# A change to a kernel

A Trainium2 kernel in Tile for eight cores. Each change is traced through the code before it is run; then its result is given, and at the end why.

## The inputs

From the reference program:

~~~python
D_MODEL = 1024
BATCH = 1
SEQ = 128
DEPTH = 2
DEC_BATCH = 1
DEC_SEQ = 512
PAST_LEN = 128
GRID_W = 64
N_HEADS = 8
N_KV = 2
HEAD_DIM = 64
GROUP = N_HEADS // N_KV
ATT_W = N_HEADS * HEAD_DIM
KV_W = N_KV * HEAD_DIM
WINDOW = 128
BLOCK = 128
ROPE_BASE = 10000.0
CONV_W = D_MODEL // 4
CONV_K = 31
POOL_W = D_MODEL // 4
POOL_SIZES = (2, 4, 8, 16)
N_POOL_G = 4
POOL_G = POOL_W // N_POOL_G
SC_W = D_MODEL // 4
SC_K = 3
N_BRANCH = 4
D_FF = 4 * D_MODEL
EPS = 1e-6
NEG = -1e30
SPLIT_SIZES = (CONV_W, CONV_W, POOL_W, SC_W, SC_W, SC_W, ATT_W, KV_W, KV_W, N_BRANCH * D_MODEL)
IN_W = 2 * CONV_W + POOL_W + 3 * SC_W + ATT_W + 2 * KV_W + N_BRANCH * D_MODEL
kernel_name = "hybrid_diffusion_parallel_mixer_step"
_drawn_inputs = setup_float32
def setup_float32(seed: int = 0) -> dict:
    key = jax.random.key(0)
    ks = jax.random.split(key, 32)
    f32 = jnp.float32
    def nrm(i, shape, scale=1.0):
        return jax.random.normal(ks[i], shape, f32) * scale
    L = DEPTH
    return {
        'x_prompt': nrm(0, (BATCH, SEQ, D_MODEL)),
        'x_sample': nrm(1, (DEC_BATCH, DEC_SEQ, D_MODEL)),
        'cache_k': nrm(2, (DEC_BATCH, DEPTH, PAST_LEN, N_KV, HEAD_DIM)),
        'cache_v': nrm(3, (DEC_BATCH, DEPTH, PAST_LEN, N_KV, HEAD_DIM)),
        'c': nrm(4, (DEC_BATCH, D_MODEL)),
        'c_ctx': nrm(5, (D_MODEL,)),
        'w_ada': nrm(6, (L, D_MODEL, 6 * D_MODEL), 0.5 * D_MODEL ** -0.5),
        'b_ada': nrm(7, (L, 6 * D_MODEL), 0.02),
        'g_pre_mix': 1.0 + nrm(8, (L, D_MODEL), 0.05),
        'g_post_mix': 1.0 + nrm(9, (L, D_MODEL), 0.05),
        'g_pre_ffn': 1.0 + nrm(10, (L, D_MODEL), 0.05),
        'g_post_ffn': 1.0 + nrm(11, (L, D_MODEL), 0.05),
        'w_in': nrm(12, (L, D_MODEL, IN_W), D_MODEL ** -0.5),
        'w_conv_a': nrm(13, (L, CONV_K, CONV_W), CONV_K ** -0.5),
        'b_conv_a': nrm(14, (L, CONV_W), 0.02),
        'ln_g_a': 1.0 + nrm(15, (L, CONV_W), 0.05),
        'ln_b_a': nrm(16, (L, CONV_W), 0.02),
        'w_a_out': nrm(17, (L, CONV_W, D_MODEL), CONV_W ** -0.5),
        'w_pool': nrm(18, (L, N_POOL_G, POOL_G, POOL_G), POOL_G ** -0.5),
        'pool_scale': 1.0 + nrm(19, (L, POOL_W), 0.1),
        'w_b_out': nrm(20, (L, POOL_W, D_MODEL), POOL_W ** -0.5),
        'w_sc': nrm(21, (L, SC_K, SC_W), SC_K ** -0.5),
        'w_c_out': nrm(22, (L, SC_W, D_MODEL), SC_W ** -0.5),
        'sink': nrm(23, (L, N_HEADS), 0.5),
        'w_d_out': nrm(24, (L, ATT_W, D_MODEL), ATT_W ** -0.5),
        'w_o': nrm(25, (L, D_MODEL, D_MODEL), D_MODEL ** -0.5),
        'w_ff1': nrm(26, (L, D_MODEL, D_FF), D_MODEL ** -0.5),
        'w_ff2': nrm(27, (L, D_FF, D_MODEL), D_FF ** -0.5),
    }
def setup_float32(seed=0):
    import zlib
    import numpy as np
    out = dict(_drawn_inputs(seed))
    spreads = {}
    factors = {'cache_k': 5.216,
     'cache_v': 4.347,
     'g_post_ffn': 3.008,
     'b_conv_a': 8.0,
     'ln_g_a': 18.434,
     'ln_b_a': 45.789,
     'sink': 53.39,
     'g_post_mix': 2.72,
     'pool_scale': 7.659}
    for name, (base, spread) in spreads.items():
        noise = np.random.default_rng([zlib.crc32(name.encode()), seed]).standard_normal(out[name].shape)
        drawn = base * np.exp(spread * noise) if base else spread * noise
        out[name] = __import__('jax').numpy.asarray(drawn.astype(out[name].dtype))
    for name, factor in factors.items():
        out[name] = (out[name] * factor).astype(out[name].dtype)
    return out
def setup_inputs():
    return {k: jnp.asarray(v).astype(jnp.bfloat16) for k, v in setup_float32(0).items()}
~~~

## The kernel

This version passes the check below. Parts that the changes do not touch are left out, as marked.

~~~python
import numpy as np
import ml_dtypes
import concourse.bass as bass
from concourse import mybir
BF = mybir.dt.bfloat16
F32 = mybir.dt.float32
I32 = mybir.dt.int32
ALU = mybir.AluOpType
ACTF = mybir.ActivationFunctionType
AX = mybir.AxisListType
G8 = [list(range(8))]
EPS = 1e-6
L = 2
C8 = ("core_a", "core_b", "hbm")
def input_shard_spec():
    return {
        "x_prompt": (None, C8, None),
        "x_sample": (None, C8, None),
        "c": (None, C8),
        "c_ctx": (C8,),
        "w_ada": (None, C8, None),
        "sink": (None, C8),
        "w_ff1": (None, None, C8),
        "w_ff2": (None, C8, None),
    }
def _tables():
# ... lines 27 to 54 left out
    for r in range(8):
        for h in range(2):
            half = sizes[2 * h + r // 4] // 2
            for c in range(16):
# ... lines 59 to 65 left out
                corr[r, ch] = 2.0 * half / cnt
    return main.astype(ml_dtypes.bfloat16), taps, corr
NX = 32
NT = {"X": NX, "Y": 80 - NX}
CH = {"X": (0, NX, ((0, NX, 0),)), "Y": (NX, 80, ((NX, 64, 0), (64, 80, 1)))}
US, PS_, ZS = 544, 528, 514
def kernel(tc, ins, outs):
# ... lines 73 to 78 left out
    V, A, PE, PL, SP = nc.vector, nc.scalar, nc.tensor, nc.gpsimd, nc.sync
    SEQ = {"S": (512, 64), "P": (128, 16)}
    TO = {"S": 0, "P": 64}
    import contextlib
    es = contextlib.ExitStack()
    with es:
        cst = es.enter_context(tc.sbuf_pool(name="cst", bufs=1))
        wp2 = es.enter_context(tc.sbuf_pool(name="wp2", bufs=3))
        wp1 = es.enter_context(tc.sbuf_pool(name="wp1", bufs=1))
        act = es.enter_context(tc.sbuf_pool(name="act", bufs=1))
        sm = es.enter_context(tc.sbuf_pool(name="sm", bufs=1))
        psum = es.enter_context(tc.psum_pool(name="psum", bufs=8))
        def ps(dt=F32):
            return psum.tile([128, 512 if dt == F32 else 1024], dt, tag="ps", name="ps")
        paced = []
        NOUT = 3
        group = {"dep": None, "on": False}
        def ld(out, in_, pace=True, q=None):
# ... lines 97 to 101 left out
            if pace:
# ... lines 103 to 107 left out
                else:
                    paced.append(inst.ins)
        def sync_dep(inst, dep):
            tc.add_manual_dep(inst, dep.name, mybir.DependencyInfo(
                mybir.DependencyClass.Sync, mybir.DependencyReason.DATA), reason="pace loads")
        @contextlib.contextmanager
        def one_load():
            group["dep"] = paced[-NOUT] if len(paced) >= NOUT else None
            group["on"] = True
            yield
            group["on"] = False
            paced.append(group["last"])
        x_tok = cst.tile([80, 1024], BF, name="x_tok")
        cond = cst.tile([128, 2], BF, name="cond")
        MC = cst.tile([128, 128 * 4 + 32 + 1024], BF, name="MC")
        rows1 = cst.tile([128, 128], BF, name="rows1")
        rows2 = cst.tile([128, 128], BF, name="rows2")
        V.memset(rows2[:], 0.0)
        I = MC[:, 0:128]
        ROT = MC[:, 128:256]
        MPREV = MC[:, 256:384]
        MNEXT = MC[:, 384:512]
        E4 = MC[:, 512:544]
        COS = MC[:, 544:1056]
        SIN = MC[:, 1056:1568]
        ada = {}
        def load_ada(l, ch, pace=True):
            w = wp2.tile([128, 2048], BF, tag="ada", name="ada")
            if pace:
                for h in range(2):
                    ld(w[:, 1024 * h:1024 * h + 1024], ins["w_ada"][l, :, ch * 2048 + 1024 * h:ch * 2048 + 1024 * h + 1024])
            else:
                ld(w[:], ins["w_ada"][l, :, ch * 2048:(ch + 1) * 2048], pace)
            ada[l, ch] = w
        warm = cst.tile([128, 1], F32, name="warm")
# ... lines 143 to 154 left out
        def load_win(l, part, pace=True, after=None):
            wv = ins["w_in"][l].rearrange("(k p) n -> p k n", p=128)
            if part == 0:
                WT = wp1.tile([128, 8, 384], BF, tag="wt", name="wt")
# ... lines 159 to 168 left out
            else:
                WG = wp1.tile([128, 8, 512], BF, tag="wg", name="wg")
# ... lines 171 to 176 left out
        tapsT = cst.tile([128, 4], F32, name="tapsT")
        sinkb = cst.tile([128, L], BF, name="sinkb")
        corr = cst.tile([64, 16], F32, name="corr")
        kcl = {l: (cst.tile([128, 64], BF, name=f"kc{l}"), cst.tile([128, 64], BF, name=f"vc{l}")) for l in range(L)}
        RW = {l: cst.tile([36, 32], BF, name=f"rw{l}") for l in range(L)}
        for l in range(L):
            V.memset(RW[l][:], 0.0)
        def small_loads():
# ... lines 185 to 188 left out
            for l in range(L):
                rw = RW[l]
                def hc(ap):
                    return ap.rearrange("i (h c) -> i h c", h=2)
                ld(hc(rw[0:31, :]), hc(ins["w_conv_a"][l])[:, :, bass.ds(pid * 16, 16)], False, PL)
                ld(hc(rw[35:36, :]), hc(ins["b_conv_a"][l:l + 1])[:, :, bass.ds(pid * 16, 16)], False, PL)
# ... lines 195 to 203 left out
        WO = {}
        def load_out(l):
            wb = wp1.tile([128, 2, 1024], BF, tag="wb", name="wb")
# ... lines 207 to 209 left out
            for h in range(2):
                t = wp1.tile([128, 128], BF, tag=f"bd{h}", name=f"bd{h}")
                V.memset(t[:], 0.0)
                bd.append(t)
            with one_load():
                for h in range(2):
                    for a in range(2):
                        ld(bd[h][64 * a:64 * a + 64, 64 * a:64 * a + 64], ins["w_pool"][l, 2 * h + a])
            wc = wp1.tile([128, 2, 1024], BF, tag="wc", name="wc")
            for h in range(2):
                ld(wc[:, h, :], ins["w_c_out"][l, 128 * h:128 * h + 128, :])
            wa = wp1.tile([128, 2, 1024], BF, tag="wa", name="wa")
            for h in range(2):
                ld(wa[:, h, :], ins["w_a_out"][l, 128 * h:128 * h + 128, :])
            wd = wp1.tile([128, 4, 1024], BF, tag="wd", name="wd")
            for R2 in range(2):
             with one_load():
              for R in range(4 * R2, 4 * R2 + 4):
                ld(wd[16 * R:16 * R + 16, :, :], ins["w_d_out"][l, 64 * R:64 * R + 64, :].rearrange("(u c) n -> c u n", c=16))
# ... lines 229 to 231 left out
            wo = wp1.tile([128, 8, 1024], BF, tag="wo", name="wo")
# ... lines 233 to 235 left out
        WF = {}
        def load_ff(l):
            f1 = wp1.tile([128, 8, 512], BF, tag="f1", name="f1")
            for hh in range(4):
                ld(f1[:, 2 * hh:2 * hh + 2, :], ins["w_ff1"][l, 256 * hh:256 * hh + 256].rearrange("(k p) n -> p k n", p=128))
            f2 = wp1.tile([128, 4, 1024], BF, tag="f2", name="f2")
            for h in range(4):
                ld(f2[:, h, :], ins["w_ff2"][l, 128 * h:128 * h + 128, :])
            WF[l] = (f1, f2)
        ones = cst.tile([128, 128], BF, name="ones")
        V.memset(ones[:], 1.0 / 1024)
        ones256 = cst.tile([128, 128], BF, name="ones256")
        V.memset(ones256[:], 1.0 / 256)
        epst = {}
        for m in (2, 8, 32):
            hi = float(np.float32(ml_dtypes.bfloat16(m * EPS)))
            t = cst.tile([128, 2, 80], BF, name=f"eps{m}")
# ... lines 253 to 255 left out
        def add_eps(ps_ap, w, m, on):
            for i in range(2):
                PE.matmul(ps_ap, on[:], epst[m][:, i, 0:w], start=False, stop=(i == 1))
        th = sm.tile([128, 2], F32, tag="th", name="th")
        A.activation(th[:], cond[:], ACTF.Tanh, scale=0.5)
        ch_ = sm.tile([128, 2], F32, tag="ch", name="ch")
        V.tensor_scalar(ch_[:], cond[:], 0.5, None, ALU.mult)
        cs = cst.tile([128, 2], BF, name="cs")
        V.scalar_tensor_tensor(cs[:], th[:], 1.0, ch_[:], ALU.add, ALU.mult)
        def bcast(out_ap, in_ap, pattern, kind, stream=None, sizes=None):
            with tc.collective(replica_groups=G8, shared_outs=[out_ap], sems=1, stream=stream) as cc:
                inc = cc.remote_dma_broadcast_einops(out_ap, in_ap, remote_sem=cc.sems[0], sizes=sizes, **{kind: pattern})
                cc.wait_inc(cc.sems[0], inc, acquire=[out_ap])
        class Block:
            def __init__(self, outs_):
                self.cm = tc.collective(replica_groups=G8, shared_outs=outs_, sems=len(outs_))
                self.cc = self.cm.__enter__()
                self.n = 0
            def send(self, out_ap, in_ap, pattern, kind, sizes=None):
                sem = self.cc.sems[self.n]
                self.n += 1
                inc = self.cc.remote_dma_broadcast_einops(out_ap, in_ap, remote_sem=sem, sizes=sizes, **{kind: pattern})
                self.cc.wait_inc(sem, inc, acquire=[out_ap])
            def close(self):
                self.cm.__exit__(None, None, None)
        MOD = {l: cst.tile([128, 48, 2], F32, name=f"mod{l}") for l in range(L)}
        MD = {}
        state = {}
        def mods(l, lo, hi, blk=None):
# ... lines 285 to 290 left out
            snd = sm.tile([128, w], F32, tag="msnd", name="msnd")
# ... lines 292 to 294 left out
            elif blk is None:
                rcv = sm.tile([128, 8, w], F32, tag="mrcv0", name="mrcv")
# ... lines 297 to 300 left out
        def mods_send(blk):
            blk.send(state[1, 0][:], state["mods1"][:], "R p f -> S p R f", "repeat")
        def mods_fin(l, lo, hi):
            rcv = state[l, lo]
            nj = 16 * (hi - lo)
            m = MOD[l][:, 16 * lo:16 * hi, :]
            V.tensor_reduce(m.rearrange("p j c -> p (j c)"), rcv[:].rearrange("p r f -> p f r"), AX.X, ALU.add)
            V.tensor_tensor(m, m, state["col1"][:, 48 * l + 16 * lo:48 * l + 16 * hi].unsqueeze(2).broadcast_to([128, nj, 2]), ALU.add)
            def g(gi):
                c = state["col1"][:, 96 + 16 * gi + 8 * l:104 + 16 * gi + 8 * l] if gi < 2 else \
                    state["col2"][:, 16 * gi - 32 + 8 * l:16 * gi - 24 + 8 * l]
                return c.unsqueeze(2).broadcast_to([128, 8, 2])
            M = MOD[l]
            for which in range(lo, hi):
                if which == 0:
                    a1 = cst.tile([128, 8, 2], F32, name=f"a1_{l}")
                    V.scalar_tensor_tensor(a1[:], M[:, 8:16, :], 1.0, g(0), ALU.add, ALU.mult)
                    MD[l, "A1"] = a1
                    MD[l, "B1"] = M[:, 0:8, :]
                elif which == 1:
                    g1 = cst.tile([128, 8, 2], F32, name=f"g1_{l}")
# ... lines 322 to 324 left out
                else:
                    a2 = cst.tile([128, 8, 2], F32, name=f"a2_{l}")
                    V.scalar_tensor_tensor(a2[:], M[:, 32:40, :], 1.0, g(2), ALU.add, ALU.mult)
                    MD[l, "A2"] = a2
                    g2 = cst.tile([128, 8, 2], F32, name=f"g2_{l}")
# ... lines 330 to 332 left out
        def rsqrt(v, w, tag, out_dt=BF, np_=128):
            yi = sm.tile([np_, w], I32, tag="ryi" + tag, name="ryi")
            V.tensor_scalar(yi[:], v.bitcast(I32), -0.5, 1597463007.0, ALU.mult, ALU.add)
            y = yi[:].bitcast(F32)
            h = sm.tile([np_, w], F32, tag="rya" + tag, name="rya")
            ro_ = sm.tile([np_, w], out_dt, tag="rout" + tag, name="rout")
            V.tensor_tensor(h[:], v, y, ALU.mult)
            V.tensor_tensor(h[:], h[:], y, ALU.mult)
            V.scalar_tensor_tensor(h[:], h[:], -10.0 / 3.0, h[:], ALU.add, ALU.mult)
            V.scalar_tensor_tensor(ro_[:], h[:], 5.0, y, ALU.add, ALU.mult)
            return ro_
        def bck(ap2d, w):
            return ap2d.unsqueeze(1).broadcast_to([128, 8, w])
        def stat(sq, w, m=8):
            pst = ps()
            for k in range(8):
                PE.matmul(pst[:, 0:w], ones[:], sq[:, k, :], start=(k == 0), stop=False)
            add_eps(pst[:, 0:w], w, m, ones)
            return pst[:, 0:w]
        def seg_op(c, out_fn, in_fn, tab, op):
            lo, hi, segs = CH[c]
            for a, b, ci in segs:
                r = V.tensor_tensor(out_fn(a, b), in_fn(a, b), tab[:, :, ci].unsqueeze(2).broadcast_to([128, 8, b - a]), op)
            return r.ins
        def hflat(t):
            return t[:].rearrange("p r k t -> p r (k t)")
        junk = act.tile([80, 1024], BF, tag="sfX0", name="junk")
        ssq = sm.tile([80, 1], F32, tag="ssq", name="ssq")
        A.activation(junk[:], x_tok[:], ACTF.Square, accum_out=ssq[:])
        v0 = sm.tile([80, 1], F32, tag="v0", name="v0")
        V.tensor_scalar(v0[:], ssq[:], 1.0 / 1024, EPS, ALU.mult, ALU.add)
        rs0 = rsqrt(v0[:], 1, "0", F32, 80)
        xrt = act.tile([80, 1024], BF, tag="sfX1", name="xrt")
# ... lines 366 to 368 left out
        col1 = cst.tile([128, 128], F32, name="col1")
# ... lines 370 to 378 left out
        x = cst.tile([128, 8, 80], F32, name="x")
        A.copy(x[:].rearrange("p k t -> p (k t)"), ptr[:, 0:640])
        mods_fin(0, 0, 1)
        H = {}
        xrv = ptx[:, 0:640].rearrange("p (k t) -> p k t", t=80)
        xr = sm.tile([128, 8, 80], BF, tag="xr", name="xr")
        hl_inst = None
        hls = {}
        for c in CH:
            lo, hi, segs = CH[c]
            seg_op(c, lambda a, b: xr[:, :, a:b], lambda a, b: xrv[:, :, a:b], MD[0, "A1"], ALU.mult)
            hl = sm.tile([128, 8, NT[c]], BF, tag="hl" + c, name="hl")
            i_ = seg_op(c, lambda a, b: hl[:, :, a - lo:b - lo], lambda a, b: xr[:, :, a:b], MD[0, "B1"], ALU.add)
            hl_inst = hl_inst or i_
            hls[c] = hl
            H[c] = act.tile([128, 8, 8, NT[c]], BF, tag="H" + c, name="H" + c)
        def flat(t):
            return t[:].rearrange("p r k t -> p r (k t)")
        with tc.collective(replica_groups=G8, shared_outs=[flat(H[c]) for c in CH], sems=2) as cc:
            incs = [cc.remote_dma_broadcast_einops(flat(H[c]), hls[c][:].rearrange("p k t -> p (k t)"), remote_sem=cc.sems[i],
                                                   repeat="R p f -> S p R f") for i, c in enumerate(CH)]
# ... lines 400 to 403 left out
        load_win(0, 1, after=hl_inst)
# ... lines 405 to 408 left out
        col2 = cst.tile([128, 128], F32, name="col2")
        WPOOL = cst.tile([128, 4, 32], BF, name="WPOOL")
        WA, WC, kcT = {}, {}, {}
        c2h = cst.tile([128, 32], F32, name="c2h")
        lngb = cst.tile([128, 8], F32, name="lngb")
        sinkf = cst.tile([128, L], F32, name="sinkf")
        nsink = cst.tile([128, L], F32, name="nsink")
        U4 = cst.tile([128, 704], BF, name="U4")
        P4 = cst.tile([128, 672], BF, name="P4")
        Z3 = cst.tile([96, 644], BF, name="Z3")
# ... lines 419 to 421 left out
        def setup_consts():
# ... lines 423 to 441 left out
            for l in range(L):
                wa_ = cst.tile([128, 8, 32], BF, name=f"WA{l}")
# ... lines 444 to 446 left out
                wc_ = cst.tile([96, 32], BF, name=f"WC{l}")
# ... lines 448 to 451 left out
                k_ = cst.tile([64, 128], BF, name=f"kcT{l}")
# ... lines 453 to 456 left out
        kvt = cst.tile([128, L, 2, 64], BF, name="kvt")
        def chain(c, psrc_fn, G, eps, A_, B_, tag):
# ... lines 459 to 461 left out
            sq = sm.tile([128, 8, NT[c]], BF, tag="sqa" + c, name="sqa")
            A.activation(sq[:].rearrange("p k t -> p (k t)"), pm[:, 0:8 * NT[c]], ACTF.Square)
            mg = sm.tile([128, 8, NT[c]], BF, tag="mg" + c, name="mg")
# ... lines 465 to 468 left out
            xs = x[:, :, lo:hi]
            V.tensor_tensor(xs, xs, mg[:], ALU.add)
            sq2 = sm.tile([128, 8, NT[c]], BF, tag="sqb" + c, name="sqb")
            state["sq2"] = A.activation(sq2[:], xs, ACTF.Square).ins
            xa = sm.tile([128, 8, NT[c]], BF, tag="xa" + c, name="xa")
# ... lines 474 to 477 left out
            hl = sm.tile([128, 8, NT[c]], BF, tag="hl" + c, name="hl")
            seg_op(c, lambda a, b: hl[:, :, a - lo:b - lo], lambda a, b: xa[:, :, a - lo:b - lo], B_(), ALU.add)
            yield
            Hn = state["out", c, tag]
# ... lines 482 to 485 left out
        def own_t(c):
            lo, hi, _ = CH[c]
            xb = sm.tile([128, 8, NT[c]], BF, tag="hl" + c, name="xb")
            A.copy(xb[:], x[:, :, lo:hi])
            pt = ps(BF)
            for k in range(8):
                PE.transpose(pt[0:NT[c], 128 * k:128 * k + 128], xb[:, k, :], I)
            xT[c] = [act.tile([NT[c], 512], BF, tag=t, name="xT") for t in (("rt1", "rt2") if c == "X" else ("qkS", "vTS"))]
            for h in range(2):
                A.copy(xT[c][h][:], pt[0:NT[c], 512 * h:512 * h + 512])
        def fin_chain(c, psrc_fn, G):
            lo, hi, segs = CH[c]
            n = NT[c]
            sq = sm.tile([128, 8, n], BF, tag="sqa" + c, name="sqa")
            mg = sm.tile([128, 8, n], BF, tag="mg" + c, name="mg")
# ... lines 501 to 518 left out
            so = act.tile([NT[c], 1024], BF, tag="so" + c, name="so")
            for h in range(2):
                V.scalar_tensor_tensor(so[:, 512 * h:512 * h + 512], pt[0:NT[c], 512 * h:512 * h + 512], rs[:], xT[c][h][:], ALU.mult, ALU.add)
            ov = outs[1][0].rearrange("(r t) d -> t r d", r=8)
            if c == "X":
# ... lines 524 to 526 left out
            else:
                for h in range(2):
# ... lines 529 to 532 left out
                    A.dma_start(out=outs[0][0].rearrange("(r t) d -> t r d", r=8)[:, :, cs_], in_=ro[64 - NX:80 - NX])
        def step(g):
            next(g, None)
        def run_layer(l, H, prev):
            WT, WG = W_in[l]
            def proj(c, lhs):
                p = ps()
                for k in range(8):
                    PE.matmul(p[:, 0:8 * NT[c]], lhs(k), H[c][:, :, k, :], start=(k == 0), stop=(k == 7))
                return p
            E0 = act.tile([64, 8, 80], BF, tag="E0", name="E0")
            E1 = act.tile([128, 8, 80], BF, tag="E1", name="E1")
            tg = act.tile([32, 8, 80], BF, tag="tg", name="tg")
            qkS = act.tile([128, 8, 64], BF, tag="qkS", name="qkS")
            qkP = act.tile([128, 8, 16], BF, tag="qkP", name="qkP")
            vTS = act.tile([128, 8, 64], BF, tag="vTS", name="vTS")
            vTP = act.tile([128, 8, 16], BF, tag="vTP", name="vTP")
            sA = act.tile([32, 8, 80], BF, tag="sA", name="sA")
            sBC = act.tile([64, 8, 80], BF, tag="sBC", name="sBC")
            sD = act.tile([64, 8, 80], BF, tag="sD", name="sD")
            def rt(c, p, p0=0, p1=128):
                return p[p0:p1, 0:8 * NT[c]].rearrange("p (r t) -> p r t", t=NT[c])
            def seqparts(c):
                return [("S", 0, NX, 0, NX)] if c == "X" else [("S", 0, 64 - NX, NX, 64), ("P", 64 - NX, 80 - NX, 0, 16)]
            def T2(c):
                p = proj(c, lambda k: WT[:, k, 256:384])
                for s, a, b, da, db in seqparts(c):
                    A.copy((qkS if s == "S" else qkP)[:, :, da:db], rt(c, p)[:, :, a:b])
            def T0(c):
                lo, hi, _ = CH[c]
                p = proj(c, lambda k: WT[:, k, 0:128])
                A.copy(E0[:, :, lo:hi], rt(c, p, 0, 64))
                for s, a, b, da, db in seqparts(c):
                    A.copy((vTS if s == "S" else vTP)[64:128, :, da:db], rt(c, p, 64, 128)[:, :, a:b])
            def T1(c):
                lo, hi, _ = CH[c]
                p = proj(c, lambda k: WT[:, k, 128:256])
                A.activation(tg[:, :, lo:hi], rt(c, p, 0, 32), ACTF.Tanh, scale=0.5)
                A.copy(E1[:, :, lo:hi], rt(c, p))
            GH = {"X": 4, "Y": 2}
            sG = {c: [act.tile([128, 8, GH[c], NT[c]], BF, tag=f"sG{c}{h}", name="sG") for h in range(4 // GH[c])] for c in CH}
            RG = {c: [act.tile([128, 8, GH[c], NT[c]], BF, tag=f"RG{c}{h}", name="RG") for h in range(4 // GH[c])] for c in CH}
            RA = act.tile([128, 2, 80], BF, tag="RA", name="RA")
            RBC = act.tile([128, 4, 80], BF, tag="RBC", name="RBC")
            RD = act.tile([128, 4, 80], BF, tag="RD", name="RD")
            H2 = {c: act.tile([128, 8, 8, NT[c]], BF, tag="H2" + c, name="H2") for c in CH}
            kvr = act.tile([128, 8, 256], BF, tag="kvr", name="kvr") if l == L - 1 else None
            rgf = {c: [t[:].rearrange("p r j t -> p r (j t)") for t in RG[c]] for c in CH}
            last = l == L - 1
            def gate(c, g):
                p = proj(c, lambda k: WG[:, k, 128 * g:128 * g + 128])
                A.activation(sG[c][g // GH[c]][:, :, g % GH[c], :], rt(c, p), ACTF.Tanh, scale=0.5)
            def send_gates(c, h):
                mb.send(rgf[c][h], sG[c][h][:].rearrange("p r j t -> p r (j t)"), "R p S f -> S p R f", "rearrange")
            todo = [(c, g) for c in CH for g in range(4)]
            def fill(k):
                for _ in range(k):
                    if todo:
                        c, g = todo.pop(0)
                        gate(c, g)
                        if g % GH[c] == GH[c] - 1:
                            send_gates(c, g // GH[c])
            def open_mix():
                outs_ = rgf["X"] + rgf["Y"] + [RA[:], RBC[:], RD[:]] + [hflat(H2[c]) for c in CH]
                if l == 0:
                    state[0, 1] = act.tile([128, 8, 64], F32, tag="kvr", name="mrcv")
                    outs_.append(state[0, 1][:])
                    state[1, 0] = act.tile([128, 8, 96], F32, tag="mrcv2", name="mrcv")
                    outs_.append(state[1, 0][:])
                if last:
                    outs_.append(kvr[:])
                state["blk", "m"] = Block(outs_)
                for c in CH:
                    state["out", c, "m"] = H2[c]
                return state["blk", "m"]
            W = WO[l]
            wbf = W["wb"]
            bdts = []
            def fold_a():
                for h in range(2):
                    pt = ps(BF)
                    PE.transpose(pt[:, 0:128], W["bd"][h][:], I)
                    bdt = sm.tile([128, 128], BF, tag=f"bdt{h}", name="bdt")
                    V.tensor_scalar(bdt[:], pt[:, 0:128], col2[:, 40 + 2 * l + h:41 + 2 * l + h], None, ALU.mult)
                    bdts.append(bdt)
            def fold_b():
                for h in range(2):
                    for hh in range(2):
                        pw = ps()
                        PE.matmul(pw[:], bdts[h][:], W["wb"][:, h, 512 * hh:512 * hh + 512], start=True, stop=True)
                        (A.copy if hh else V.tensor_copy)(wbf[:, h, 512 * hh:512 * hh + 512], pw[:])
            qT = {s: act.tile([64, SEQ[s][0]], BF, tag="qT" + s, name="qT") for s in SEQ}
            kT = {s: act.tile([64, SEQ[s][0]], BF, tag="kT" + s, name="kT") for s in SEQ}
            t1 = act.tile([128, 512], BF, tag="rt1", name="rt1")
            t2 = act.tile([128, 512], BF, tag="rt2", name="rt2")
            def rope(c):
                a, b = (0, NX) if c == "X" else (NX, 64)
                w = b - a
                def g(ap):
                    return ap.rearrange("p (r t) -> p r t", t=64)[:, :, a:b]
                rp = ps()
                PE.matmul(rp[:, 0:8 * w], ROT, qkS[:, :, a:b], start=True, stop=True)
                V.tensor_tensor(g(t1[:]), qkS[:, :, a:b], g(COS), ALU.mult)
                V.tensor_tensor(g(t2[:]), rp[:, 0:8 * w].rearrange("p (r t) -> p r t", t=w), g(SIN), ALU.mult)
                V.tensor_tensor(g(qT["S"][:]), g(t1[0:64, :]), g(t2[0:64, :]), ALU.add)
                V.tensor_tensor(g(kT["S"][:]), g(t1[64:128, :]), g(t2[64:128, :]), ALU.add)
                if c == "Y":
                    qkPf = qkP[:].rearrange("p r t -> p (r t)")
                    V.tensor_copy(qT["P"][:], qkPf[0:64, :])
                    V.tensor_copy(kT["P"][:], qkPf[64:128, :])
            def convin(t, o0, c, fn):
                for s, da, db in ([("S", 0, NX)] if c == "X" else [("S", NX, 64), ("P", 0, 16)]):
                    n, tr = SEQ[s]
                    o = o0 + (0 if s == "S" else (US if t is U4 else PS_ if t is P4 else ZS))
                    fn(t[0:32, o:o + n].rearrange("p (r t) -> p r t", r=8)[:, :, da:db], slice(TO[s] + da, TO[s] + db))
            def in_u(c):
                convin(U4, 15, c, lambda d_, k: V.scalar_tensor_tensor(d_, tg[:, :, k], 1.0, E0[0:32, :, k], ALU.add, ALU.mult))
            def in_zp(c):
                convin(P4, 8, c, lambda d_, k: A.copy(d_, E1[96:128, :, k]))
                convin(Z3, 1, c, lambda d_, k: V.tensor_tensor(d_, E0[32:64, :, k], E1[32:64, :, k], ALU.mult))
            if prev is None:
                T0("X")
                T1("X")
                T2("X")
                with tc.issue_after(hl_inst):
                    setup_consts()
                mb = open_mix()
# ... lines 660 to 663 left out
            else:
                step(prev)
                step(prev)
                T0("X")
                T1("X")
                step(prev)
                T2("X")
                step(prev)
                gate("X", 0)
                fold_a()
# ... lines 674 to 699 left out
            mx = sm.tile([128, 5], F32, tag="mx", name="mx")
            nm = sm.tile([128, 5], F32, tag="nm", name="nm")
            sums = sm.tile([128, 5], F32, tag="sums", name="sums")
            esk = sm.tile([128, 5], F32, tag="esk", name="esk")
            rr = sm.tile([128, 5], F32, tag="rr", name="rr")
            scs, wid = [], []
            for bi, (s, b) in enumerate(blocks):
                sc = ps()
                if s == "S":
# ... lines 709 to 712 left out
                    if b > 0:
                        mm.append((sc[:, 0:128], I, MPREV))
                    if b < 3:
                        mm.append((sc[:, w - 128:w], I, MNEXT))
                    mm.append((sc[:, w:w + 128], q_, kcT[l][:]))
                    mm.append((sc[:, 0:w], q_, kT[s][:, 128 * lo:128 * hi]))
                    for i, (o, a_, b_) in enumerate(mm):
                        PE.matmul(o, a_, b_, start=(i == 0), stop=(i == len(mm) - 1), skip_group_check=True)
# ... lines 721 to 724 left out
                V.reduce_max(mx[:, bi:bi + 1], sc[:, 0:w], AX.X)
                scs.append(sc)
                wid.append(w)
                if bi in (1, 4):
                    g = slice(0, 2) if bi == 1 else slice(2, 5)
                    V.tensor_scalar(nm[:, g], mx[:, g], -0.125, nsink[:, l:l + 1], ALU.mult, ALU.min)
            Pm = []
            for bi in range(5):
                pb = act.tile([128, 512], BF, tag="pb", name="pb", bufs=5)
                A.activation(pb[:, 0:wid[bi]], scs[bi][:, 0:wid[bi]], ACTF.Exp, bias=nm[:, bi:bi + 1], scale=0.125, accum_out=sums[:, bi:bi + 1])
                Pm.append(pb)
                if bi == 1:
                    A.activation(esk[:], nm[:], ACTF.Exp, bias=sinkf[:, l:l + 1])
                if bi in (1, 4):
                    g = slice(0, 2) if bi == 1 else slice(2, 5)
                    V.tensor_tensor(rr[:, g], sums[:, g], esk[:, g], ALU.add)
                    V.reciprocal(rr[:, g], rr[:, g])
            for bi, k in enumerate(blocks):
# ... lines 743 to 754 left out
            def att_pt(s, b):
                Pm, w, rr = att[s, b]
                dg = sm.tile([128, 128], BF, tag="dg", bufs=2, name="dg")
                V.tensor_scalar(dg[:], I, rr, None, ALU.mult)
                ptp = ps()
                for j in range(w // 128):
                    PE.matmul(ptp[:, 128 * j:128 * j + 128], Pm[:, 128 * j:128 * j + 128], dg[:], start=True, stop=True)
                pts = act.tile([128, 512], BF, tag="pts", name="pts", bufs=4)
                (A.copy if b % 2 or l else V.tensor_copy)(pts[:, 0:w], ptp[:, 0:w])
                att[s, b] = (pts, w)
# ... lines 765 to 777 left out
            def att_fin(s):
                n, tr = SEQ[s]
                (A.copy if l else V.tensor_copy)(sD[:, :, TO[s]:TO[s] + tr], po[s][0:64, 0:n].rearrange("p (r t) -> p r t", r=8))
            Vt = {}
            for s in SEQ:
# ... lines 783 to 788 left out
                Vt[s] = act.tile([128, nb, 64], BF, tag="Vt" + s, name="Vt")
                A.copy(Vt[s][:].rearrange("p b d -> p (b d)"), pv[:, 0:64 * nb])
            att_pt("S", 0)
            att_pt("S", 1)
            for s in SEQ:
                n, tr = SEQ[s]
                sl = slice(TO[s], TO[s] + tr)
                uo, po_, zo = (0, 0, 0) if s == "S" else (US, PS_, ZS)
                pb_ = ps()
                for i in range(4):
                    PE.matmul(pb_[32:64, 0:n], WPOOL[:, i, :], P4[:, po_ + 4 * i:po_ + 4 * i + n], start=(i == 0), stop=(i == 3))
                A.copy(sBC[0:32, :, sl], pb_[32:64, 0:n].rearrange("p (r t) -> p r t", r=8))
                ne = n // 8 - 1
                edge = sm.tile([64, 2, 8], F32, tag="edge" + s, name="edge")
                pe_ = pb_[32:64, 0:n].rearrange("p (b e) -> p b e", e=8)[:, 0:ne + 1:ne, :]
                ue_ = P4[32:64, po_ + 7:po_ + 7 + n].rearrange("p (b e) -> p b e", e=8)[:, 0:ne + 1:ne, :]
                V.tensor_tensor(edge[32:64], pe_, ue_, ALU.add)
                V.tensor_tensor(edge[32:64], edge[32:64], corr[32:64, :].rearrange("p (b e) -> p b e", e=8), ALU.mult)
                eb0, eb1 = (0, 77) if s == "S" else (8, 79)
                V.tensor_tensor(sBC[0:32].rearrange("p r (b e) -> p (r b) e", e=8)[:, eb0:eb1 + 1:eb1 - eb0, :], edge[32:64], ue_, ALU.subtract)
                pc = ps()
                PE.matmul(pc[64:96, 0:n], WC[l][:], Z3[:, zo:zo + n], start=True, stop=True)
                V.tensor_tensor(sBC[32:64, :, sl], pc[64:96, 0:n].rearrange("p (r t) -> p r t", r=8), E1[64:96, :, sl], ALU.mult)
            mb.send(RBC[:], sBC[:], "R (i c) S t -> S (R c) i t", "rearrange", sizes={"c": 16})
            d = sm.tile([128, 2, 80], F32, tag="lnd", name="lnd")
            aT = sm.tile([128, 2, 80], BF, tag="lnaT", name="lnaT")
            dq = sm.tile([128, 2, 80], BF, tag="lndq", name="lndq")
            def ln_mean():
                Xa = RA[:]
                pmn = ps()
                for h in range(2):
                    PE.matmul(pmn[:, 0:80], ones256[:], Xa[:, h, :], start=(h == 0), stop=(h == 1))
                V.tensor_tensor(d[:], Xa, pmn[:, 0:80].unsqueeze(1).broadcast_to([128, 2, 80]), ALU.subtract)
                A.activation(dq[:], d[:], ACTF.Square)
            def ln_var():
                pvr = ps()
                for h in range(2):
                    PE.matmul(pvr[:, 0:80], ones256[:], dq[:, h, :], start=(h == 0), stop=False)
                add_eps(pvr[:, 0:80], 80, 2, ones256)
                return pvr
            def ln_out(pvr):
                y = rsqrt(pvr[:, 0:80], 80, "ln", F32)
                V.tensor_tensor(d[:], d[:], y[:].unsqueeze(1).broadcast_to([128, 2, 80]), ALU.mult)
                for h in range(2):
                    V.tensor_scalar(d[:, h, :], d[:, h, :], lngb[:, 2 * l + h:2 * l + h + 1], lngb[:, 4 + 2 * l + h:5 + 2 * l + h], ALU.mult, ALU.add)
                lt = sm.tile([128, 2, 80], F32, tag="lnt", name="lnt")
                A.activation(lt[:], d[:], ACTF.Tanh)
                V.scalar_tensor_tensor(aT[:], lt[:], 1.0, d[:], ALU.add, ALU.mult)
            if l == 0:
                fill(1)
                att_pv("S", 0)
                att_pt("S", 2)
                fill(1)
                att_pv("S", 1)
                att_pt("S", 3)
                ln_mean()
                fill(1)
                att_pv("S", 2)
                att_pt("P", 0)
                pvr = ln_var()
                att_pv("S", 3)
                att_fin("S")
                ln_out(pvr)
                att_pv("P", 0)
                att_fin("P")
            else:
                att_pt("S", 2)
                att_pt("S", 3)
                ln_mean()
                att_pv("S", 0)
                fill(1)
                att_pt("P", 0)
                pvr = ln_var()
                att_pv("S", 1)
                ln_out(pvr)
                att_pv("S", 2)
                att_pv("S", 3)
                att_fin("S")
                att_pv("P", 0)
                att_fin("P")
            mb.send(RD[:], sD[:], "R (u c) S t -> S (R c) u t", "rearrange", sizes={"c": 16})
            if l == 0:
                fold_a()
                mods(0, 1, 3, mb)
                fold_b()
                mods_fin(0, 1, 3)
            pk = ps(BF)
            PE.transpose(pk[:, 0:64], kT["P"][:], I[0:64, 0:64])
            A.copy(kvt[:, l, 0, :], pk[:, 0:64])
            A.copy(kvt[:, l, 1, :], Vt["P"][:, 0, :])
            if last:
                mb.send(kvr[:], kvt[:].rearrange("p l a d -> p (l a d)"), "R p f -> S p R f", "repeat")
                for ll in range(L):
                    for oi in range(2):
                        SP.dma_start(out=outs[2 + oi][0, ll], in_=kvr[:, 0:8:4, 128 * ll + 64 * oi:128 * ll + 64 * oi + 64])
            M = {c: act.tile([128, 8, NT[c]], BF, tag="M" + c, name="M") for c in CH}
            def mix(br, c):
                lo, hi, _ = CH[c]
                wt, nk, rhs = {2: (W["wc"], 2, lambda k: RBC[:, 2 + k, lo:hi]),
                               1: (wbf, 2, lambda k: RBC[:, k, lo:hi]),
                               0: (W["wa"], 2, lambda k: aT[:, k, lo:hi]),
                               3: (W["wd"], 4, lambda k: RD[:, k, lo:hi])}[br]
                Mf = M[c][:].rearrange("p k t -> p (k t)")
                pp = ps()
                for ct in range(8):
                    for k in range(nk):
                        PE.matmul(pp[:, NT[c] * ct:NT[c] * (ct + 1)], wt[:, k, 128 * ct:128 * ct + 128], rhs(k), start=(k == 0), stop=(k == nk - 1))
                g_ = GH[c]
                tm = M[c] if br == 2 else sm.tile([128, 8, NT[c]], BF, tag="tm", bufs=2, name="tm")
                def hv(ap, h):
                    return ap.rearrange("p (r j t) -> p r j t", r=2, t=NT[c])[:, :, g_ * h:g_ * h + g_, :].rearrange("p r j t -> p r (j t)")
                for h in range(4 // g_):
                    r = V.scalar_tensor_tensor(hv(tm[:].rearrange("p k t -> p (k t)"), h), RG[c][h][:, 2 * br:2 * br + 2].rearrange("p r j t -> p r (j t)"),
                                               1.0, hv(pp[:, 0:8 * NT[c]], h), ALU.add, ALU.mult)
                if br != 2:
                    r = V.tensor_tensor(Mf, Mf, tm[:].rearrange("p k t -> p (k t)"), ALU.add)
                state["mix"] = r.ins
            def wo_part(pm, c, M, cts):
                for ct in cts:
                    for k in range(8):
                        PE.matmul(pm[:, NT[c] * ct:NT[c] * (ct + 1)], W["wo"][:, k, 128 * ct:128 * ct + 128], M[:, k, :], start=(k == 0), stop=(k == 7))
                return pm
            def wo_fn(c, M):
                return lambda: wo_part(ps(), c, M, range(8))
            def mix_chain(c, M):
                return chain(c, wo_fn(c, M), lambda: MD[l, "G1"], 32, lambda: MD[l, "A2"], lambda: MD[l, "B2"], "m")
            if l == 0:
                fill(1)
                for br in (2, 1, 0, 3):
                    mix(br, "X")
                fill(1)
                cx = mix_chain("X", M["X"])
                step(cx)
                with tc.issue_after(state["modfin"]):
                    step(cx)
                fill(1)
                with tc.issue_after(state["sq2"]):
                    fill(4)
                step(cx)
                mix(2, "Y")
                mix(1, "Y")
                step(cx)
                mix(0, "Y")
                mix(3, "Y")
            else:
                fill(4)
                for br in (2, 1, 0, 3):
                    mix(br, "X")
                for br in (2, 1, 0):
                    mix(br, "Y")
                cx = mix_chain("X", M["X"])
                with tc.issue_after(state["mix"]):
                    step(cx)
                mix(3, "Y")
                step(cx)
            cy = mix_chain("Y", M["Y"])
            if l + 1 < L:
                with one_load():
                    load_win(l + 1, 0)
                load_win(l + 1, 1)
                load_out(l + 1)
                load_ff(l + 1)
            f1, f2 = WF[l]
            F, SF, RF = {}, {}, {}
            def ff1(c, j):
                if j == 0:
                    F[c] = act.tile([128, 4, 8 * NT[c]], BF, tag="F" + c, name="F")
                p = ps()
                for k in range(8):
                    PE.matmul(p[:, 0:8 * NT[c]], f1[:, k, 128 * j:128 * j + 128], H2[c][:, :, k, :], start=(k == 0), stop=(k == 7))
                rl = sm.tile([128, 8 * NT[c]], BF, tag="rl", bufs=2, name="rl")
                A.activation(rl[:], p[:, 0:8 * NT[c]], ACTF.Relu)
                V.tensor_tensor(F[c][:, j, :], rl[:], rl[:], ALU.mult)
            def ff2(c, ct):
                if ct == 0:
                    SF[c] = [act.tile([128, 8, 4, NT[c]], BF, tag=f"sf{c}{h}", name="sf") for h in range(2)]
                p = ps()
                for k in range(4):
                    PE.matmul(p[:, 0:8 * NT[c]], f2[:, k, 128 * ct:128 * ct + 128], F[c][:, k, :], start=(k == 0), stop=(k == 3))
                (V.tensor_copy if ct % 4 == 1 and c == "X" else A.copy)(SF[c][ct // 4][:, :, ct % 4, :], rt(c, p))
                if ct % 4 == 3:
                    ff_send(c, ct // 4)
            def rff(c, h):
                return RF[c][h][:].rearrange("p r c t -> p r (c t)")
            def ff_send(c, h):
                fb.send(rff(c, h), SF[c][h][:].rearrange("p r c t -> p r (c t)"), "R p S f -> S p R f", "rearrange")
            def sum_fn(c):
                def f():
                    pf = ps()
                    for h in range(2):
                        for R in range(8):
                            PE.matmul(pf[:, 4 * NT[c] * h:4 * NT[c] * (h + 1)], I, RF[c][h][:, R, :, :].rearrange("p c t -> p (c t)"), start=(R == 0), stop=(R == 7))
                    return pf
                return f
            def sum_half(c):
                def f(h):
                    pf = ps()
                    for R in range(8):
                        PE.matmul(pf[:, 0:4 * NT[c]], I, RF[c][h][:, R, :, :].rearrange("p c t -> p (c t)"), start=(R == 0), stop=(R == 7))
                    return pf
                return f
            def ff_chain(c):
                if last:
                    return fin_chain(c, sum_half(c), lambda: MD[l, "G2"])
                return chain(c, sum_fn(c), lambda: MD[l, "G2"], 8, lambda: MD[l + 1, "A1"], lambda: MD[l + 1, "B1"], "f")
            if l:
                pmy = wo_part(ps(), "Y", M["Y"], range(4))
                step(cx)
                step(cx)
                cy = chain("Y", lambda: wo_part(pmy, "Y", M["Y"], range(4, 8)), lambda: MD[l, "G1"], 32, lambda: MD[l, "A2"], lambda: MD[l, "B2"], "m")
            step(cy)
            ff1("X", 0)
            step(cy)
            ff1("X", 1)
            ff1("X", 2)
            if l == 0:
                mods(1, 0, 3, None)
            ff1("X", 3)
            step(cy)
            step(cy)
            if l == 0:
                mods_send(mb)
            if last:
                own_t("X")
            mb.close()
            outs_ = []
            for c in CH:
                RF[c] = [act.tile([128, 8, 4, NT[c]], BF, tag=f"rf{c}{h}", name="rf") for h in range(2)]
                outs_ += [rff(c, h) for h in range(2)]
            if last:
                state["ro", "X"] = wp1.tile([NX, 8, 1024], BF, tag="wo", name="ro")
                state["ro", "Y"] = [wp1.tile([80 - NX, 8, 512], BF, tag=t, name="ro") for t in ("wg", "wd")]
                outs_ += [state["ro", "X"][:]] + [t[:] for t in state["ro", "Y"]]
            else:
                for c in CH:
                    state["out", c, "f"] = act.tile([128, 8, 8, NT[c]], BF, tag="H" + c, name="H" + c)
                    outs_.append(hflat(state["out", c, "f"]))
            fb = state["blk", "f"] = Block(outs_)
            for ct in range(8):
                ff2("X", ct)
            if l == 0:
                mods_fin(1, 0, 3)
            for j in range(3):
                ff1("Y", j)
            fx = ff_chain("X")
            step(fx)
            ff1("Y", 3)
            if last:
                own_t("Y")
            else:
                step(fx)
            for ct in range(0, 5):
                if ct == 2 and last:
                    step(fx)
                ff2("Y", ct)
            if not last:
                step(fx)
            for ct in range(5, 8):
                ff2("Y", ct)
            step(fx)
            fy = ff_chain("Y")
            if last:
                for _ in range(3):
                    step(fy)
                fb.close()
                return None, None
            return {"X": state["H", "X", "f"]}, fy
        prev = None
        for l in range(L):
            H, prev = run_layer(l, H, prev)
~~~

## The check

Each version is built for the chip and then run in the instruction-level simulator with its race detector on. The run must end, and the outputs must be finite and agree with the reference within bounds. A version can fail by a data race, a semaphore race, a deadlock, NaN or inf, wrong values, a read of memory that it has not written, or a refusal by the build. The simulator fills memory that was never written with NaN and refuses most reads of bytes that still belong to an earlier tile. Tile gives a tile its slot at its first write; tiles of one tag take their slots in the order in which the code first writes them, while other ready work may be reordered; a deadlock over slots is found when the kernel is built.

## Change 1, to the kernel above

~~~diff
--- before.py
+++ after.py
@@ -921,11 +921,11 @@
                 step(cx)
                 with tc.issue_after(state["modfin"]):
                     step(cx)
+                mix(2, "Y")
                 fill(1)
                 with tc.issue_after(state["sq2"]):
                     fill(4)
                 step(cx)
-                mix(2, "Y")
                 mix(1, "Y")
                 step(cx)
                 mix(0, "Y")
@@ -937,10 +937,12 @@
                 for br in (2, 1, 0):
                     mix(br, "Y")
                 cx = mix_chain("X", M["X"])
-                with tc.issue_after(state["mix"]):
+                gated = state["mix"]
+                with tc.issue_after(gated):
                     step(cx)
                 mix(3, "Y")
-                step(cx)
+                with tc.issue_after(gated):
+                    step(cx)
             cy = mix_chain("Y", M["Y"])
             if l + 1 < L:
                 with one_load():
~~~

### Trace

1. The diff, in order.
 - Hunk 1, layer 0: `mix(2, "Y")` moves from behind `fill(1)`, `fill(4)` and `step(cx)` to in front of all three. It touches RBC, `RG["Y"][0]`, `RG["Y"][1]`, `M["Y"]`, `W["wc"]` and one `ps` slot.
 - Hunk 2, layer 1: `gated = state["mix"]` is saved, and the second `step(cx)` also runs inside `tc.issue_after(gated)`. It adds ordering edges only.

2. Operands of the moved call. With br=2, `rhs` is `RBC[:, 2 + k, lo:hi]`, lo=32, hi=80. `mb.send(RBC[:], ...)` is written before the attention tail, and `mix(2, "X")` has already used RBC, so that read has its acquire. `W["wc"]` is likewise already read by the X mix. The product goes to `pp` columns 0 to 383, 1536 bytes, inside one bank. `tm = M["Y"]` is written first here, and `mix(1, "Y")` adds to it later, so the accumulation order holds.

3. Gate operand. `GH["Y"]` is 2, so `for h in range(4 // g_)` makes two trips. They read `RG["Y"][0][:, 4:6]` and `RG["Y"][1][:, 4:6]`, each [128, 2, 2, 48]. Who writes these bytes? Only `mb.send(rgf[c][h], ...)` in `send_gates`, with its `wait_inc(sem, inc, acquire=[out_ap])`. `fill` calls `send_gates` when `g % GH[c] == GH[c] - 1`: after Y gate 1 for half 0, after Y gate 3 for half 1.

4. Count of `todo`: X0, X1, X2, X3, Y0, Y1, Y2, Y3. Printed layer-0 pops before the mixes: one before `att_pv("S", 0)`, one before `att_pv("S", 1)`, one after `ln_mean()`, one before the X mixes, making four. After the fourth, X3 is done and `send_gates("X", 0)` has run, exactly in time for `mix(2, "X")`. The `fill(1)` after the X mixes pops Y0, which sends nothing.
 Before the change, `fill(1)` then popped Y1 and sent half 0; `fill(4)` popped Y2 and Y3, sent half 1, and found the list empty. Only then came `mix(2, "Y")`.
 After the change, with these counts, `mix(2, "Y")` is written when only Y0 has been computed: neither Y half has been sent.

5. Could left-out lines pop more? Lines 660 to 663 and 674 to 699 are not printed and may contain fills. Half 1 would be complete in time only if the left-out lines hold at least three pops on the layer-0 path. The printed lines settle on four before X and four for Y, and the `issue_after(state["sq2"])` wrapper orders the gates' Tanh instructions, which has an effect only if gates remain there. One or two hidden pops would still leave half 1 unsent.

6. Would Tile repair the order? Dependencies come from traced accesses. The VectorE read of `RG["Y"]` is traced before the send and its acquire, so no read-after-write edge can point to them. Peers need not wait for it, since the block was opened earlier by `open_mix`. The read therefore meets a buffer that nothing on layer 0 has filled: tags `RGY0` and `RGY1` have no earlier user in printed code. Peers' later writes would also be unordered with this read, so a race is a second description of the same fault.

7. Hunk 2. Is there a cycle? `gated` is the last VectorE instruction of `mix(0, "Y")`, traced before both steps; `mix(3, "Y")` rebinds `state["mix"]` but not `gated`. The edges point backward on VectorE's own queue, so no loop forms. The body of `chain` is partly left out, but edges to an already traced instruction cannot wait on it.

8. PSUM slots. The moved `pp` is freed by its two VectorE readers, and no gate result written after it is required for slot release in the traced dependency graph. Eight `ps` slots cover it together with the chain's `pm`; no slot cycle appears.

9. Weighing. Hunk 2 looks harmless. Hunk 1 puts the read of `RG["Y"]` before the send that fills it, by the printed counts on every schedule. The expected first failure is a read of never-written memory; a race with the peers' writes is the neighbouring form. The remaining doubt is fills in unseen lines.

Verdict before the run: it reads memory that it has not written, or goes out of bounds (chance of passing: 13 in 100).

### Result

The version read memory that it had not written, or went out of bounds.

~~~text
concourse.bass_interp.WorkerFailure: Worker process crashed during simulation: 4 (exit code 1), 6 (exit code 1)
Worker 4 raised RuntimeError: Attempt to read data for sbuf tensor RG_384 (id: 90) accessed memory that's uninitialized
(The other workers' errors are in this exception's `raised`, and on stderr.)
~~~

## Trying a fix

Steps 4 and 6 found this: the moved `mix(2, "Y")` reads `RG["Y"]` before the Y halves are sent. `RG_384`, uninitialized on worker 4, is likely one of those halves; worker 6's error is not printed. The read must follow `fill(4)`, yet can still precede `step(cx)`.

~~~diff
--- before.py
+++ after.py
@@ -922,8 +922,8 @@
                 with tc.issue_after(state["modfin"]):
                     step(cx)
-                mix(2, "Y")
                 fill(1)
                 with tc.issue_after(state["sq2"]):
                     fill(4)
+                mix(2, "Y")
                 step(cx)
                 mix(1, "Y")
~~~

All eight gates are popped and both Y halves sent before the mix is written, so its reads wait for the counts. The new risk is one `ps` slot taken before the third chain step, and a VectorE read that waits for peers ahead of that step. Peers' gate sends depend on nothing in the chain's later steps, so a cycle is unlikely. The second hunk is untested but only adds backward edges. Chance of passing: 88 in 100.

The patched version passed the check.

The pass confirms the order. It does not prove hunk 2 alone, nor anything on a chip, where the patched version was not run. The patch cures the fault but gives up the mix's place ahead of both fills, keeping one `step(cx)` of the advance. "before the Y halves are sent" holds for half 1 only: half 0 was sent. "The read must follow `fill(4)`" is too wide: half 0's need not.

## Why change 1 failed

Only half 1 was read too early. `send_gates` sends it when `fill` pops Y gate 3, which the fills behind the moved mix still had to do; with the pops of the left-out lines counted, half 0 had already been sent. That count of half 0 rests on lines which are not printed, and the message does not name the half. That half 1 was unsent does not rest on them: half 1 is the last to be sent, and the patch moves only the mix behind the fills.

The deciding rule is a settled fact on `cc.wait_inc`: by default it executes nothing, and of this core's accesses of the `acquire=` buffer only the later ones wait for the count. The early read of half 1 waits for no count of its send, and it is that tile's first use in layer 0. The original was protected by writing the mix after `fill(4)`.

On a chip (not run) the multiply would take whatever SBUF held, and peers' pushes could land meanwhile: wrong values, with no error.

The trace in hindsight. The forecast before the first run was right. Steps 3 and 6 decided it: the only writer of `RG["Y"]`, and a read traced before the acquire.

Step 4 is false in "pops Y0, which sends nothing" and "neither Y half has been sent". The left-out lines hold one or two pops ahead of the X mixes, so that `fill(1)` reached Y1 or Y2 and half 0 was sent by then. "`fill(1)` then popped Y1 and sent half 0" falls with it: half 0 went out earlier. So do "`fill(4)` popped Y2 and Y3", since at most Y3 was left for it, and "exactly in time", since X3 was popped before the last pop ahead of the X mixes.

Step 5's "four before X and four for Y" is false as well: five or six pops came before the X mixes. Its bound holds, that one or two hidden pops leave half 1 unsent. Step 6's buffer "that nothing on layer 0 has filled" is true of half 1 only. Step 9's conclusion holds for half 1, but the printed counts alone do not settle it, as the step's own last sentence allows.

The second hunk stays unchanged in the patched version, which passed, so step 7's conclusion stands for the two together. The possible race with peers' writes is absent there, since each half is read after its acquire, so the read waits for the count of the peers' writes.

To carry over. When a consumer is moved ahead of calls that pop work from a list, count which sends have been written by then, for each half it reads; of the accesses of its acquired buffer, `wait_inc` protects only those that are written after it.
